# A change to a kernel

A Trainium2 kernel in raw Bass. Each change is traced through the code before it is run; then its result is given, and at the end why.

## The inputs

From the reference program:

~~~python
D_MODEL = 1024
BATCH = 1
SEQ = 512
DEPTH = 1
CHUNK = 64
Q_BLOCK = 128
FOX_HEADS = 8
FOX_HEAD_DIM = 64
FOX_WIDTH = FOX_HEADS * FOX_HEAD_DIM
DIFF_HEADS = 4
DIFF_HEAD_DIM = 64
DIFF_V_DIM = 2 * DIFF_HEAD_DIM
DIFF_WIDTH = DIFF_HEADS * DIFF_V_DIM
N_BRANCH = 2
IN_COLS = 3 * FOX_WIDTH + FOX_HEADS + 3 * DIFF_WIDTH + N_BRANCH * D_MODEL
N_GROUPS = 4
EXPERTS_PER_GROUP = 8
N_EXPERTS = N_GROUPS * EXPERTS_PER_GROUP
TOP_K_EXPERT = 2
D_EXPERT = D_MODEL // 2
MOE_BLOCK = 128
EPS = 1e-6
MIX_WIDTH = D_MODEL
NSA_WIDTH = MIX_WIDTH // 2
NSA_HEAD_DIM = 64
NSA_HEADS = NSA_WIDTH // NSA_HEAD_DIM
NSA_KV_HEADS = 2
NSA_GROUP = NSA_HEADS // NSA_KV_HEADS
NSA_KV_WIDTH = NSA_KV_HEADS * NSA_HEAD_DIM
CMP_STRIDE = 16
CMP_BLOCK = 2 * CMP_STRIDE
CMP_HIDDEN = 4 * NSA_HEAD_DIM
SEL_BLOCK = 64
N_SELECT = 16
WINDOW = 512
FORCED_SCORE = 1.0e4
MLSTM_WIDTH = MIX_WIDTH - NSA_WIDTH
MLSTM_HEADS = 4
MLSTM_V_DIM = MLSTM_WIDTH // MLSTM_HEADS
MLSTM_QK_DIM = MLSTM_V_DIM // 2
def setup_inputs(seed=0):
    out = dict(first_inputs(seed))
    for name, value in second_inputs(seed + 1).items():
        if name != "x":
            out[name + "_2"] = value
    return out
def setup_inputs(seed=0):
    import zlib
    import numpy as np
    out = dict(_drawn_inputs(seed))
    spreads = {}
    factors = {'lam_q1': 8.0,
     'g_subln': 2.99,
     'b_group': 6.534,
     'b_expert': 4.48,
     'g_final': 3.643,
     'cmp_pos_k_2': 64.0,
     'cmp_pos_v_2': 7.589,
     'conv_b_2': 6.98,
     'mlstm_norm_2': 3.799,
     'mix_norm_post_2': 3.595,
     'xattn_norm_pre_2': 4.37,
     'mem_norm_2': 2.757,
     'xattn_norm_post_2': 16.22,
     'ffn_norm_pre_2': 12.398,
     'ffn_norm_post_2': 24.637}
    for name, (base, spread) in spreads.items():
        noise = np.random.default_rng([zlib.crc32(name.encode()), seed]).standard_normal(out[name].shape)
        drawn = base * np.exp(spread * noise) if base else spread * noise
        out[name] = __import__('jax').numpy.asarray(drawn.astype(out[name].dtype))
    for name, factor in factors.items():
        out[name] = (out[name] * factor).astype(out[name].dtype)
    return out
~~~

## The kernel

This version passes the check below. Parts that the changes do not touch are left out, as marked.

~~~python
from contextlib import ExitStack
from itertools import chain
import numpy as np
import concourse.bass as bass
from concourse import mybir
F32 = mybir.dt.float32
FR = mybir.dt.float32r
U32 = mybir.dt.uint32
ALU = mybir.AluOpType
ACT = mybir.ActivationFunctionType
AX = mybir.AxisListType.X
NEG = -1.0e30
EPS = 1e-6
LAM_INIT = 0.8 - 0.6
CAP = 64
# ... lines 16 to 30 left out
CCOL = {"ident": (0, 128), "causal": (128, 256), "ones": (256, 384)}
# ... lines 32 to 81 left out
def build(nc, io):
    with ExitStack() as ctx:
        S = Signals(nc, ctx)
# ... lines 85 to 124 left out
        def thirds(ap, k):
            return ap.rearrange("p (k n) -> p k n", k=k)
        ident, ones = C("ident"), C("ones")
# ... lines 128 to 143 left out
        def scaled_free(nm, t):
            n = len(STAGED.get(nm, (halves, [TQ]))[0])
            return [("turned", nm, t - n, 1)] if t >= n else []
        def gained(nm, t, half):
# ... lines 148 to 163 left out
        def dense(job, name, c0, n, kc=8, k0=0, mode="F", group=None, at=None):
            e = len(entries) if at is None else at
            if mode == "F":
                step = min(n, 2048 // kc // 128 * 128)
                parts = [(slice(0, kc), slice(c, c + step)) for c in range(0, n, step)]
            else:
                step = 2048 // n
                parts = [(slice(k, k + step), slice(0, n)) for k in range(0, kc, step)]
            jobs[job] = [len(pieces) + m for m in range(len(parts))]
            for m, (ks, cs) in enumerate(parts):
                pieces.append((e, ks, cs, m == len(parts) - 1, group))
# ... lines 175 to 194 left out
        after = {n: moe_end + i for i, n in enumerate(("mk0", "nq", "cs", "mk1", "mqk", "ck", "wn", "mv", "cv"))}
# ... lines 196 to 240 left out
        def piece(p):
            e, ks, cs, _, _ = pieces[p]
            kc, n = ks.stop - ks.start, cs.stop - cs.start
# ... lines 244 to 259 left out
        rows = carve(10240, 1024)
        first_squares = carve(9216, 1024)
        frow, ftmp = rows[0:8, 0:512], rows[0:8, 512:1024]
        fz, zr = carve(8192, 1024)[0:8, 0:512], carve(8192, 1024)[0:8, 512:1024]
        diag = C("causal").rearrange("p (o n) -> p o n", o=1).broadcast_to([128, 4, 128])
# ... lines 265 to 315 left out
        XG = [carve(1024 * i, 1024) for i in range(2)]
        YO = halves
        XTF, HCOL = carve(2048, 1024).rearrange("p (k m n) -> p k m n", k=8, m=2), thirds(tq[:, 0:256], 4)
# ... lines 319 to 321 left out
        gain_moe = sb("gain_moe", 8)[:, :]
# ... lines 323 to 353 left out
        def row_of(ap, n, m):
            return ap[:, 0:n].rearrange("p (o n) -> p o n", o=1).broadcast_to([128, m, n])
# ... lines 356 to 399 left out
        r_z = zero_t[0:4, :].broadcast_to([4, 512])
# ... lines 401 to 421 left out
        def program(live):
# ... lines 423 to 426 left out
            def take(*key, hold=False, banks=None):
                banks = banks or pool[0]
                n = turn.get(banks, 0)
                while banks[n % len(banks)] in held:
                    n += 1
                turn[banks] = n + 1
                b = banks[n % len(banks)]
                if holder[b] is not None:
                    for w in pe_at(("free",) + holder[b]):
                        te.wait_ge(*w)
                holder[b], where[key] = key, b
                if hold:
                    held.add(b)
                return PS[b]
            def give(*key):
                held.discard(where[key])
            def bank(*key):
                return PS[where[key]]
# ... lines 445 to 486 left out
            def ve_lead_to(p):
                while led[0] <= p:
                    n = led[0]
                    led[0] += 1
                    e, ks, cs, last, _ = pieces[n]
# ... lines 492 to 494 left out
                    ve.tensor_tensor(lo, loaded(e)[:, ks, cs], hi.bitcast(F32), ALU.subtract).then_inc(
                        *ve_done("weights low", ("low", n), *([("entry used", e)] if last else [])))
            def se_lead_to(p):
                while led[1] <= p:
                    n = led[1]
                    led[1] += 1
                    e, ks, cs, _, _ = pieces[n]
# ... lines 502 to 504 left out
                    se.copy(hi, loaded(e)[:, ks, cs]).then_inc(*se_done("weights high", ("high", n)))
# ... lines 506 to 512 left out
            def beats_F(job, x, kc, n=512, banks=None):
                c = 0
                for p in jobs[job]:
                    hi, lo = piece(p)
                    for m in range(per_piece(job)):
# ... lines 518 to 520 left out
                        ms = slice(128 * m, 128 * m + 128)
# ... lines 522 to 530 left out
            def beats_C(job, x, banks=None):
                for i, p in enumerate(jobs[job]):
                    hi, lo = piece(p)
                    for t in range(4):
# ... lines 535 to 537 left out
                        ts = slice(128 * t, 128 * t + 128)
# ... lines 539 to 577 left out
            def pe_T(job, x, after=(), nt=4, tick=no_tick, early=None, behind=None):
# ... lines 579 to 581 left out
                for i, p in enumerate(names):
# ... lines 583 to 586 left out
                    for t in range(nt):
# ... lines 588 to 590 left out
                        ts = slice(128 * t, 128 * t + 128)
# ... lines 592 to 647 left out
            def pe_norm(nm, what, t, half=0):
                if what == "flip":
# ... lines 650 to 652 left out
                    for k in range(4):
                        kk = 4 * half + k
                        it = te.transpose(ps[:, 128 * k:128 * k + 128], scaled(nm, t)[:, 128 * kk:128 * kk + 128],
                                          ident)
                    it.then_inc(*pe_done("tiles turned", ("turned", nm, t, half)))
            def se_norm(nm, src3, nt, dst, what, t, half=0):
# ... lines 659 to 670 left out
                elif what == "flip":
                    for w in se_at(("gained", nm, t, half)):
                        se.wait_ge(*w)
                    se.copy(dst[0][:, 4 * half:4 * half + 4, 128 * t:128 * t + 128],
                            thirds(gained(nm, t, half), 4)).then_inc(
# ... lines 676 to 691 left out
            def ve_gain(nm, t, half):
                a, _ = PCOL[nm]
                gain = par[:, a + 4 * half:a + 4 * half + 4].rearrange("p (k o) -> p k o", o=1)\
                    .broadcast_to([128, 4, 128])
                for w in ve_at(("turned", nm, t, half), ("par",), *gained_free(nm, t, half)):
                    ve.wait_ge(*w)
                ve.tensor_tensor(thirds(gained(nm, t, half), 4), thirds(bank("norm", nm, t, half)[:, :], 4), gain,
                                 ALU.mult).then_inc(
                    *ve_done("tiles gained", ("gained", nm, t, half), ("free", "norm", nm, t, half)))
            def ve_norm_low(nm, dst, t):
# ... lines 702 to 704 left out
                ve.tensor_tensor(lo, thirds(gained(nm, t, 1), 4), hi.bitcast(F32), ALU.subtract).then_inc(
# ... lines 706 to 733 left out
            def ge_norm(nm, dst, what, t, half=0):
                if what == "flip" and half == 0:
# ... lines 736 to 738 left out
                    ge.tensor_tensor(lo, thirds(gained(nm, t, 0), 4), hi.bitcast(F32), ALU.subtract).then_inc(
                        *ge_done("tokens low by pool", ("normlow", nm, t, 0)))
            def pe_entry(nm, job, x, flips=(), tick=no_tick, stage=None):
                for half in range(2):
                    ts = slice(256 * half, 256 * half + 256)
                    for w in pe_at(*[("normlow", nm, t, h) for t in (2 * half, 2 * half + 1) for h in range(2)]):
                        te.wait_ge(*w)
                    for c in range(len(jobs[job]) * per_piece(job)):
# ... lines 747 to 749 left out
                        ms = slice(128 * m, 128 * m + 128)
# ... lines 751 to 786 left out
            def pe_turn(key, sc, chunks):
# ... lines 788 to 790 left out
                for n, (o, w_) in enumerate(chunks):
                    it = te.transpose(ps[0:w_, 128 * n:128 * n + 128], sc[:, o:o + w_], ident)
                it.then_inc(*pe_done("scores turned", ("turned",) + key))
            def se_turn(key, pt, chunks, freed):
                w_, m = chunks[0][1], 128 * len(chunks)
                for w in se_at(("turned",) + key, *freed):
                    se.wait_ge(*w)
                se.copy(pt[0:w_, 0:m], bank(*key)[0:w_, 0:m]).then_inc(
                    *se_done("turned copies", ("pt",) + key, ("free",) + key))
# ... lines 800 to 820 left out
            def ve_head_table(h, key, roots):
                ve.tensor_tensor(thirds(head_scratch[key][:, 512:1024], 4),
                                 ident.rearrange("p (o n) -> p o n", o=1).broadcast_to([128, 4, 128]),
                                 roots.rearrange("p (k o) -> p k o", o=1).broadcast_to([128, 4, 128]),
                                 ALU.mult).then_inc(*ve_done("head roots", ("headroots", key, h)))
            def ve_head(h, key, what, gain):
# ... lines 827 to 834 left out
                elif what == "times":
                    for w in ve_at(("headspread", key, h)):
                        ve.wait_ge(*w)
                    vstep(ve.scalar_tensor_tensor(o2, bank("head spread", key, h)[:, :], gain, o2, ALU.mult, ALU.mult),
# ... lines 839 to 848 left out
            def pe_row(key, h, row, heads):
                ps = take("row", key, h)
                mm(ps[:, :], ident[0:heads, h:h + 1].broadcast_to([heads, 128]), row, True, True).then_inc(
                    *pe_done("rows", ("row", key, h)))
# ... lines 853 to 857 left out
            def ge_row(key, h, tab):
                for w in ge_at(("rowed", key, h)):
                    ge.wait_ge(*w)
                ge.tensor_tensor(thirds(tab[1], 4), thirds(tab[0], 4), diag, ALU.add).then_inc(
                    *ge_done("masked rows", ("masked", key, h)))
# ... lines 863 to 883 left out
            def split8(key, part=slice(0, 8)):
                return [("lo8", key, c) for c in range(8)[part]]
            def sp_start():
# ... lines 887 to 903 left out
                sp.dma_start(io["vd"].rearrange("h (a e) n -> (h a) e n", e=8),
                             vr.rearrange("p (o n) -> p o n", o=1).broadcast_to([128, 8, 1024])).then_inc(
                    *sp_done("bias rows stored", ("vd",), by=16))
# ... lines 907 to 911 left out
            def ve_start():
# ... lines 913 to 932 left out
                ve.tensor_copy(thirds(rlx, 8), rl.rearrange("p (h o) -> p h o", o=1)
                               .broadcast_to([33, 8, 16])).then_inc(*ve_done("biases repeated", ("rlx",)))
# ... lines 935 to 960 left out
            EARLY = [("rows",), ("forget",), ("forget sum",), ("lambda",)]
            def pe_early(what):
                if what == "rows":
                    for half in range(2):
# ... lines 965 to 967 left out
                        mm(ps[:, :], rlx, oh[:, 512 * half:512 * half + 512], True, True).then_inc(
                            *pe_done("rows", ("vrow", half)))
# ... lines 970 to 983 left out
            def se_early(what):
                if what == "rows":
# ... lines 986 to 998 left out
            def ve_early(what):
                if what == "rows":
# ... lines 1001 to 1049 left out
            def pe_diff():
# ... lines 1051 to 1055 left out
                for part, u in steps(16, 2, 3, True):
# ... lines 1057 to 1061 left out
                    if part == "A":
                        for m in range(2):
                            ps = take("ds", u, m)
                            r = slice(64 * m, 64 * m + 64)
# ... lines 1066 to 1081 left out
            def ve_diff():
# ... lines 1083 to 1085 left out
                for part, u in steps(16, 2, 3, True):
# ... lines 1087 to 1091 left out
                    if part == "B":
                        for m in range(2):
                            sc = SR1[(2 * u + m) % 4]
                            for w in ve_at(("ds", u, m), *([("turned", "dt", u - 2)] if m == 0 and u > 1 else [])):
# ... lines 1096 to 1201 left out
            def pe_fox():
# ... lines 1203 to 1209 left out
                for part, u in steps(16, 2, 3, True):
# ... lines 1211 to 1216 left out
                    if part == "A":
                        for m in range(2):
                            ps = take("fs", u, m)
                            r = slice(64 * m, 64 * m + 64)
# ... lines 1221 to 1244 left out
            def ve_fox():
# ... lines 1246 to 1249 left out
                for part, u in steps(16, 2, 3, True):
# ... lines 1251 to 1257 left out
                    if part == "B":
                        for m in range(2):
# ... lines 1260 to 1263 left out
                            for w in ve_at(("fs", u, m), ("masked", "f", 2 * p + m),
                                           *([("turned", "ft", u - 3, m)] if u > 2 else [])):
# ... lines 1266 to 1330 left out
            def pe_gates():
                pe_F("gb0", H2, 8)
                for half, which in BRANCHES:
                    pe_F(f"p{which}{half}", fox2 if which == "a" else diff2, 4,
                         split8("O", slice(0, 4) if which == "a" else slice(4, 8)))
# ... lines 1336 to 1395 left out
            def pe_turn_x(t, half):
# ... lines 1397 to 1399 left out
                for k in range(4):
                    kk = 4 * half + k
                    it = te.transpose(ps[:, 128 * k:128 * k + 128], X3[:, t, 128 * kk:128 * kk + 128], ident)
                it.then_inc(*pe_done("tiles turned", ("xturned", t, half)))
# ... lines 1404 to 1418 left out
            def pe_wo():
                pe_T("wo0", Y2, early=[split8("y", slice(0, 4)), split8("y", slice(4, 8))])
# ... lines 1421 to 1442 left out
            def ve_wo():
                walk_T(ve_lead, "wo0", lambda t: ve_add_wo(0, t))
                gain = Pm("g_moe").rearrange("p (k o) -> p k o", o=1).broadcast_to([128, 8, 36])
# ... lines 1446 to 1455 left out
                ve.tensor_tensor(thirds(w36p, 8)[:, :, 0:36], thirds(w36, 8), gain, ALU.mult).then_inc(
                    *ve_done("router weights gained", ("w36g",)))
# ... lines 1458 to 1460 left out
            def ge_wo():
                for w in ge_at(*S.ends("gates"), ("logits", 0), ("logits", 1)):
                    ge.wait_ge(*w)
                for i in range(2):
                    ge.memset(XG[i], 0.0).then_inc(*ge_done("gather places cleared", ("cleared", i)))
            def sp_first():
# ... lines 1467 to 1480 left out
                for c in range(8):
                    a, _ = PCOL["g_moe"]
                    src = bass.AP(io["par"].tensor, io["par"].offset + a + c, [[8 * NPAR, 16], [NPAR, 8]])
                    sp.dma_start(gain_moe[16 * c:16 * c + 16, :], src, allow_slow_non_contiguous=True).then_inc(
                        *sp_done("expert gains", ("gain_moe",), by=16))
# ... lines 1486 to 1490 left out
            def pe_logit_tiles(j):
                ps = take("logit tiles", j)
                for w in pe_at(("logit rows", j)):
                    te.wait_ge(*w)
                te.transpose(ps[:, 0:128], logit_rows[:, j, :], ident).then_inc(
                    *pe_done("tiles turned", ("logit tiles", j)))
# ... lines 1497 to 1522 left out
            def se_store_rows(half, t):
                cs = slice(512 * half, 512 * half + 512)
                for w in se_at(("xadd", half, t)):
                    se.wait_ge(*w)
                se.dma_start(hd[128 * t:128 * t + 128, cs], X3[:, t, cs]).then_inc(
                    *se_done(f"rows stored {half} {t}", ("stored", half, t), by=16))
# ... lines 1529 to 1557 left out
            def ve_onehot(dst, src, mx, n, mn):
                io_b = row_of(iotam, n, 4)
                vstep(ve.tensor_tensor(dst, src, mx.broadcast_to([128, 4, n]), ALU.is_equal))
                vstep(ve.tensor_tensor(dst, dst, io_b, ALU.mult))
                vstep(ve.tensor_reduce(mn, dst, AX, ALU.min))
                vstep(ve.tensor_tensor(dst, io_b, mn.broadcast_to([128, 4, n]), ALU.is_equal))
# ... lines 1564 to 1568 left out
            def ve_logit_rows(j):
                for w in ve_at(("logits", j)):
                    ve.wait_ge(*w)
                ve.tensor_copy(logit_rows[:, j, :], bank("logits", j)[:, 0:128]).then_inc(
                    *ve_done("vector copies", ("logit rows", j), ("free", "logits", j)))
# ... lines 1574 to 1581 left out
                          *([("free", "logit tiles", j)] if m else []))
            def ve_router():
# ... lines 1584 to 1616 left out
                vstep(ve.tensor_tensor(O8, row_of(iotam, 32, 8), e8.broadcast_to([128, 8, 32]), ALU.is_equal))
                vstep(ve.tensor_tensor(Cn[:, 0:4, :], O1, O2, ALU.add), ("Cn",))
                for w in range(2):
                    ve.tensor_tensor(B8[:, :, w, :], O8, vals_r[w].broadcast_to([128, 8, 32]), ALU.mult)
                ve.tensor_tensor(gx, L[:, :, 0:4], gm.broadcast_to([128, 4, 4]), ALU.subtract).then_inc(
# ... lines 1622 to 1629 left out
                vstep(ve.tensor_tensor(R8r, row_of(iota, CAP, 8), rk8.broadcast_to([128, 8, CAP]), ALU.is_equal),
                      ("R8",))
                vstep(ve.tensor_copy(cnt, counts[:, 4, :]), ("free", "ranks"))
                of_tile = norm_small["g_moe"][1].rearrange("p (t o) -> p t o", o=1).broadcast_to([128, 4, 32])
# ... lines 1634 to 1657 left out
            def ge_gather(b, x_sem, after):
                for w in ge_at(*after):
                    ge.wait_ge(*w)
                out = XG[b % 2][0:CAP, :] if b >= 32 else XG[b // 2 % 2][CAP * (b % 2):CAP * (b % 2) + CAP, :]
                ge.indirect_dma_start(out=out, out_offset=None, in_=hd,
                                      in_offset=bass.IndirectOffsetOnAxis(ap=places(b, 0), axis=0),
                                      bounds_check=511, oob_is_err=False).then_inc(
                    *ge_done(f"{x_sem}rows in place {b % 2 if b >= 32 else b % 4}", ("rows", b), by=16))
            def x_pe_rows(b, take_, sig):
                for half in range(2):
                    ps = take_("xt", b, half)
                    for w in pe_at(("rows scaled", b)):
                        te.wait_ge(*w)
                    for k in range(4):
                        kk = 4 * half + k
                        it = te.transpose(ps[:, CAP * k:CAP * k + CAP], XG[b % 2][0:CAP, 128 * kk:128 * kk + 128],
                                          ident[0:CAP, 0:CAP])
                    it.then_inc(*pe_done(f"{sig}rows turned", ("xt", b, half)))
            def x_ve_rows(b, sig, after):
                ga = PCOL["g_moe"][0]
                xt = thirds(XT[b % 2][:, 0:8 * CAP], 8)
                for w in ve_at(("rows", b)):
                    ve.wait_ge(*w)
                ve.tensor_scalar(XG[b % 2][0:CAP, :], XG[b % 2][0:CAP, :], rsx[0:CAP, b - 32:b - 31], None,
                                 ALU.mult).then_inc(*ve_done(f"{sig}rows scaled", ("rows scaled", b)))
                for half in range(2):
                    gain = par[:, ga + 4 * half:ga + 4 * half + 4].rearrange("p (k o) -> p k o", o=1)\
                        .broadcast_to([128, 4, CAP])
                    for w in ve_at(("xt", b, half), *after):
                        ve.wait_ge(*w)
                    ve.tensor_tensor(xt[:, 4 * half:4 * half + 4, :], thirds(bank("xt", b, half)[:, 0:4 * CAP], 4),
                                     gain, ALU.mult).then_inc(
                        *ve_done(f"{sig}rows gained", ("xd", b, half), ("free", "xt", b, half)))
            def x_pe_up(b, take_, sig, W, ready, used):
                xt = thirds(XT[b % 2][:, 0:8 * CAP], 8)
                for w in range(2):
                    ps = take_("up", b, w)
                    for s in pe_at(("xd", b, 0), ("xd", b, 1), ready[w]):
                        te.wait_ge(*s)
                    for c in range(4):
                        for k in range(8):
                            it = mm(ps[:, c * CAP:(c + 1) * CAP], W[w][:, k, 128 * c:128 * c + 128], xt[:, k, :],
                                    k == 0, k == 7)
                    it.then_inc(*pe_done(f"{sig}expert products", ("up", b, w), used[w]))
            def x_se_up(b, sig, after):
                m = 4 * CAP
                for w in se_at(("up", b, 0), *after):
                    se.wait_ge(*w)
                se.activation(HID[b % 2][:, 0:m], bank("up", b, 0)[:, 0:m], ACT.Silu).then_inc(
                    *se_done(f"{sig}gates", ("silu", b), ("free", "up", b, 0)))
            def x_ve_up(b, sig, after):
                m = 4 * CAP
                for w in ve_at(("silu", b), ("up", b, 1), *after):
                    ve.wait_ge(*w)
                ve.tensor_tensor(HDT[b % 2][:, 0:m], HID[b % 2][:, 0:m], bank("up", b, 1)[:, 0:m], ALU.mult).then_inc(
                    *ve_done(f"{sig}hidden", ("hid", b), ("free", "up", b, 1)))
            def x_pe_down(b, take_, sig, W, ready, used):
                h = HDT[b % 2]
                for half in range(2):
                    ps = take_("down", b, half)
                    for s in pe_at(("hid", b), ready):
                        te.wait_ge(*s)
                    for k in range(4):
                        it = mm(ps[0:CAP, :], h[:, k * CAP:(k + 1) * CAP], W[:, k, 512 * half:512 * half + 512],
                                k == 0, k == 3)
                    it.then_inc(*pe_done(f"{sig}expert rows", ("down", b, half), *([used] if half else [])))
            def x_se_down(b, sig, after):
                for w in se_at(("down", b, 0), *after):
                    se.wait_ge(*w)
                se.copy(YO[b % 2][0:CAP, 0:512], bank("down", b, 0)[0:CAP, :]).then_inc(
                    *se_done(f"{sig}scalar copies", ("y", b, 0), ("free", "down", b, 0)))
            def x_ve_down(b, sig, after):
                for w in ve_at(("down", b, 1), *after):
                    ve.wait_ge(*w)
                ve.tensor_copy(YO[b % 2][0:CAP, 512:1024], bank("down", b, 1)[0:CAP, :]).then_inc(
                    *ve_done(f"{sig}vector copies", ("y", b, 1), ("free", "down", b, 1)))
            def ge_scatter(b, sig):
                for w in ge_at(("y", b, 0), ("y", b, 1)):
                    ge.wait_ge(*w)
                ge.indirect_dma_start(out=yd, out_offset=bass.IndirectOffsetOnAxis(ap=places(b, 1), axis=0),
                                      in_=YO[b % 2][0:CAP, :], in_offset=None, bounds_check=1023,
                                      oob_is_err=False).then_inc(
# ... lines 1740 to 1745 stand in the diff
                    for w in pe_at(("rows", 2 * m), ("rows", 2 * m + 1)):
                        te.wait_ge(*w)
                    for k in range(4 * half, 4 * half + 4):
                        it = te.transpose(ps[:, 128 * (k % 4):128 * (k % 4) + 128], XG[m % 2][:, k:1024:8], ident)
                    it.then_inc(*pe_done("rows turned", ("ert", m, half)))
            def ve_rows(m):
                for half in range(2):
                    ks = slice(4 * half, 4 * half + 4)
                    gain = gain_moe[:, ks].rearrange("p (k o) -> p k o", o=1).broadcast_to([128, 4, 2 * CAP])
                    for w in ve_at(("ert", m, half), ("gain_moe",), *([("up", 2 * m - 1, 1)] if m else [])):
                        ve.wait_ge(*w)
                    ve.tensor_tensor(XTF[:, ks, :, :].rearrange("p k m n -> p k (m n)"),
                                     thirds(bank("ert", m, half)[:, :], 4), gain, ALU.mult).then_inc(
                        *ve_done("rows gained", ("xgain", m, half), ("free", "ert", m, half)))
            def pe_up(b):
                for w in range(2):
                    e = entry_of(b, w)
                    W = thirds(loaded(e), 8)
                    ps = take("up", b, w)
# ... lines 1765 to 1771 stand in the diff
                                    W[:, k, 256 * half:256 * half + 256], k == 0, k == 7)
                    it.then_inc(*pe_done("expert products", ("up", b, w), ("entry used", e)))
            def se_hidden(b):
                for w in se_at(("up", b, 0), ("rsc",), *([("hid", b - 1)] if b else [])):
                    se.wait_ge(*w)
                se.activation(GATE, bank("up", b, 0)[:, 0:256], ACT.Silu, scale=rsc[:, b:b + 1]).then_inc(
                    *se_done("gates", ("silu", b), ("free", "up", b, 0)))
            def ve_hidden(b):
                for w in ve_at(("silu", b), ("up", b, 1), *([("hturn", b - 1)] if b else [])):
                    ve.wait_ge(*w)
                ve.scalar_tensor_tensor(HROW, bank("up", b, 1)[:, 0:256], rsc[:, b:b + 1], GATE, ALU.mult,
                                        ALU.mult).then_inc(
                    *ve_done("hidden", ("hid", b), ("free", "up", b, 1)))
            def pe_turn_hidden(b):
                ps = take("hturn", b)
                for s in pe_at(("hid", b)):
                    te.wait_ge(*s)
                for k in range(4):
                    for half in range(2):
                        a = CAP * half
                        it = mm(ps[a:a + CAP, CAP * k:CAP * k + CAP], HROW[a:a + CAP, k:256:4],
                                ident[a:a + CAP, a:a + CAP], True, True)
                it.then_inc(*pe_done("hidden turned", ("hturn", b)))
            def se_turned(b):
                for w in se_at(("hturn", b), *([("down", b - 1)] if b else [])):
                    se.wait_ge(*w)
                se.copy(HCOL, thirds(bank("hturn", b)[:, 0:4 * CAP], 4)).then_inc(
                    *se_done("hidden columns", ("hcol", b), ("free", "hturn", b)))
            def pe_down(b):
                e = entry_of(b, 2)
                W = thirds(loaded(e), 4)
                ps = take("down", b)
                for s in pe_at(("hcol", b), ("load", e)):
                    te.wait_ge(*s)
                for k in range(4):
                    for half in range(2):
                        it = mm(ps[CAP * half:CAP * half + CAP, :], HCOL[:, k, :],
                                W[:, k, 512 * half:512 * half + 512], k == 0, k == 3)
                it.then_inc(*pe_done("expert products", ("down", b), ("entry used", e)))
            def se_down(b):
                for w in se_at(("down", b), *([("out", b - 2)] if b > 1 else [])):
                    se.wait_ge(*w)
                se.copy(YO[b % 2][0:CAP, 0:512], bank("down", b)[0:CAP, :]).then_inc(
                    *se_done("scalar copies", ("y", b, 0), ("free", "down", b)))
            def ve_down(b):
                for w in ve_at(("down", b), *([("out", b - 2)] if b > 1 else [])):
                    ve.wait_ge(*w)
# ... lines 1819 to 1825 stand in the diff
                    if b < 31 and b % 2:
                        pe_rows((b + 1) // 2)
                    if b:
                        pe_down(b - 1)
                    if b < 32:
                        pe_turn_hidden(b)
                    if b == 23:
                        ps = take("extra idx")
                        for w in pe_at(("BX",)):
                            te.wait_ge(*w)
                        for n in range(8):
                            mm(ps[0:CAP, 0:2 * NEX], R8r[:, n, :], BX[:, n, :, :], n == 0, n == 7)
                        ps = take("extra roots")
                        for n in range(8):
                            it = mm(ps[0:CAP, 0:NEX], R8[:, n, :], q8[:, n, 0:NEX], n == 0, n == 7)
                        it.then_inc(*pe_done("ranks", ("extra sum",)))
                    if b == 29:
                        pe_memory()
                S.close("pe", "experts")
            def pe_memory():
                for t in range(2):
                    for half in range(2):
                        ps = take("norm", "mem", t, half)
                        for w in pe_at(("normed", "mem", t)):
                            te.wait_ge(*w)
                        for k in range(4):
                            kk = 4 * half + k
                            it = te.transpose(ps[:, 128 * k:128 * k + 128], memt[:, t, 128 * kk:128 * kk + 128], ident)
                        it.then_inc(*pe_done("tiles turned", ("turned", "mem", t, half)))
            def se_memory():
                ssq, rstd = norm_small["mem"]
                for w in se_at(("memt",), ("eps",)):
                    se.wait_ge(*w)
                se.activation(mem_squares[:, 0, :], memt[:, 0, :], ACT.Square, accum_out=ssq[:, 0:1])
                sstep(se.activation(mem_squares[:, 1, :], memt[:, 1, :], ACT.Square, accum_out=ssq[:, 1:2]))
                se.activation(rstd[:, 0:2], ssq[:, 0:2], ACT.Sqrt, bias=eps_t, scale=1.0 / 1024.0).then_inc(
                    *se_done("roots", ("root", "mem")))
            def ve_memory_scale():
                _, rstd = norm_small["mem"]
                for w in ve_at(("root", "mem")):
                    ve.wait_ge(*w)
                vstep(ve.reciprocal(rstd[:, 0:2], rstd[:, 0:2]))
                for t in range(2):
                    ve.tensor_scalar(memt[:, t, :], memt[:, t, :], rstd[:, t:t + 1], None, ALU.mult).then_inc(
                        *ve_done("tiles scaled", ("normed", "mem", t)))
            def ve_memory_gain():
                for t in range(2):
                    for half in range(2):
                        a = PCOL["mem"][0] + 4 * half
                        gain = par[:, a:a + 4].rearrange("p (k o) -> p k o", o=1).broadcast_to([128, 4, 128])
                        for w in ve_at(("turned", "mem", t, half)):
                            ve.wait_ge(*w)
                        ve.tensor_tensor(memT[:, 4 * half:4 * half + 4, 128 * t:128 * t + 128],
                                         thirds(bank("norm", "mem", t, half)[:, :], 4), gain, ALU.mult).then_inc(
# ... lines 1880 to 1886 stand in the diff
                    if b < 31 and b % 2:
                        ve_rows((b + 1) // 2)
                    if b:
                        ve_down(b - 1)
                    if 2 <= b < 22 or b == 24:
                        go(places_, 1)
                    if b == 28:
                        ve_memory_scale()
                    elif b == 30:
                        ve_memory_gain()
                S.close("ve", "experts")
            def se_experts():
                for b in range(33):
                    if b < 32:
                        se_hidden(b)
                    if b:
                        se_down(b - 1)
                    if b < 32:
                        se_turned(b)
                    if b == 27:
                        se_memory()
                S.close("se", "experts")
            def ge_experts():
                for w in ge_at(("idx",), *STORED, ("cleared", 0), ("cleared", 1)):
                    ge.wait_ge(*w)
                for b in range(4):
                    ge_gather(b, "", [])
                for b in range(33):
                    if b < 28:
                        ge_gather(b + 4, "", [("ert", b // 2, 0), ("ert", b // 2, 1)])
                    if b:
                        ge_scatter(b - 1, "")
            def sp_experts():
                for b in range(32):
                    sp_used(entry_of(b, 0), entry_of(b, 1))
                    if b:
                        sp_used(entry_of(b - 1, 2))
                    if b == 25:
                        for w in sp_at(("extra idx",)):
                            sp.wait_ge(*w)
                        sp.dma_start(memt, io["mem"].rearrange("(t p) n -> p t n", p=128)).then_inc(
                            *sp_done("memory", ("memt",), by=16))
                sp_used(entry_of(31, 2))
            def ve_extra_places():
                vstep(ve.tensor_scalar(ex, cnt, CAP + 0.5, None, ALU.is_ge))
                for m in range(2, NLIM + 1):
                    vstep(ve.tensor_scalar(t32, cnt, CAP * m + 0.5, None, ALU.is_ge))
                    vstep(ve.tensor_tensor(ex, ex, t32, ALU.add))
                yield True
                vstep(ve.memset(t32, 0.0))
                vstep(ve.tensor_tensor_scan(cin, ex, t32, 0.0, ALU.add, ALU.add))
                vstep(ve.tensor_tensor(exs, cin, ex, ALU.subtract))
                for j in range(NEX):
                    vstep(ve.tensor_scalar(t32, cin, j + 0.5, None, ALU.is_lt))
                    vstep(ve.tensor_reduce(eid[:, j:j + 1], t32, AX, ALU.add))
                    yield True
                vstep(ve.tensor_scalar(eid[:, 0:NEX], eid[:, 0:NEX], 31.0, None, ALU.min))
                vstep(ve.tensor_copy(eid[:, NEX:NEX + 1], cin[:, 31:32]))
                vstep(ve.tensor_copy(eidu[:, :], eid))
                yield True
                exb = exs.rearrange("p (o n) -> p o n", o=1).broadcast_to([128, 8, 32])
                vstep(ve.tensor_tensor(q8, O8, exb, ALU.mult))
                vstep(ve.tensor_reduce(xs8, q8, AX, ALU.add))
                vstep(ve.tensor_scalar(bb8, rk8, CAP - 0.5, None, ALU.is_ge))
                vstep(ve.tensor_copy(tb8, bb8))
                yield True
                for m in range(2, NLIM + 1):
                    vstep(ve.tensor_scalar(t8, rk8, CAP * m - 0.5, None, ALU.is_ge))
                    vstep(ve.tensor_tensor(bb8, bb8, t8, ALU.add))
                yield True
                vstep(ve.tensor_scalar(rr8, bb8, -float(CAP), None, ALU.mult))
                vstep(ve.tensor_tensor(rr8, rr8, rk8, ALU.add))
                vstep(ve.tensor_tensor(bb8, bb8, xs8, ALU.add))
                vstep(ve.tensor_tensor(bb8, bb8, tb8, ALU.mult))
                vstep(ve.tensor_scalar(bb8, bb8, -1.0, None, ALU.add))
                for w in ve_at(("idx sum",)):
                    ve.wait_ge(*w)
                vstep(ve.tensor_tensor(R8r, row_of(iota, CAP, 8), rr8.broadcast_to([128, 8, CAP]), ALU.is_equal))
                vstep(ve.tensor_tensor(OX, row_of(iota, NEX, 8), bb8.broadcast_to([128, 8, NEX]), ALU.is_equal))
                of_tile = norm_small["g_moe"][1].rearrange("p (t o) -> p t o", o=1).broadcast_to([128, 4, NEX])
                for w in range(2):
                    ve.tensor_tensor(q8[:, 4 * w:4 * w + 4, 0:NEX], OX[:, 4 * w:4 * w + 4, :], of_tile, ALU.mult)
                ve.tensor_tensor(BX[:, :, 0, :], OX, vals_r[0].broadcast_to([128, 8, NEX]), ALU.mult)
                vstep(ve.tensor_tensor(BX[:, :, 1, :], OX, vals_r[1].broadcast_to([128, 8, NEX]), ALU.mult), ("BX",))
# ... lines 1971 to 1973 left out
                vstep(ve.tensor_copy(rsx[0:CAP, :], bank("extra roots")[0:CAP, 0:NEX]), ("free", "extra roots"))
# ... lines 1975 to 2020 left out
            def ge_extra():
                def body(b):
                    ge_gather(b, "x ", [("xt", b - 2, 1)] if b > 33 else [])
                    ge_scatter(b, "x ")
                    if b == NBLK - 1:
                        for w in ge_at(("out", b - 1), ("out", b)):
                            ge.wait_ge(*w)
                        ge.memset(XG[0][0:1, 0:1], 0.0).then_inc(*ge_done("x rows all out", ("xall",)))
# ... lines 2029 to 2043 left out
            def sp_combine():
                for w in sp_at(*S.ends("experts"), *ROWS_OUT):
                    sp.wait_ge(*w)
                for t in range(4):
                    sp.dma_start(G2[t], yd[256 * t:256 * t + 256, :].rearrange("(p k) n -> p (k n)", k=2)).then_inc(
                        *sp_done(f"expert rows back {t}", ("ldy", t), by=16))
                    if t == 1:
                        sp.dma_start(gfin, io["g_final"].partition_broadcast(128)).then_inc(
                            *sp_done("final gain", ("gfin",), by=16))
# ... lines 2053 to 2170 left out
            def pe_keys(c, p, m, used):
                hi, lo = piece(p)
                ms = slice(128 * m, 128 * m + 128)
# ... lines 2174 to 2179 left out
            def pe_values():
                for t in range(4):
                    ts = slice(128 * t, 128 * t + 128)
# ... lines 2183 to 2218 left out
            def se_wall():
                for w in se_at(("wgt",), ("wif",), ("turned", "mix_pre", 3, 1), ("normlow", "mix_pre", 3, 0),
# ... lines 2221 to 2225 left out
            def ve_wall():
                none = zero_t.rearrange("p (a o) -> p a o", a=1)
                for w in ve_at(("turned", "mix_pre", 3, 1), ("normlow", "mix_pre", 3, 0)):
                    ve.wait_ge(*w)
                for wall in walls:
                    for (_, a), (b, _) in zip(WALL, WALL[1:]):
                        ve.tensor_copy(wall[:, :, a:b], none.broadcast_to([128, 8, b - a]))
# ... lines 2233 to 2273 left out
            def pe_project_nsa():
# ... lines 2275 to 2306 left out
                for t in range(4):
                    it = te.transpose(ps[:, 24 * (3 - t):24 * (3 - t) + 24], gsig[:, 128 * t:128 * t + 128], ident[0:24, 0:24])
                it.then_inc(*pe_done("scores turned", ("gat",)))
# ... lines 2310 to 2312 left out
                for n in range(2):
                    for t in range(4):
                        it = te.transpose(ps[:, 16 * n + 4 * t:16 * n + 4 * t + 4],
                                          (r_c, r_d)[n][:, 128 * t:128 * t + 128], ident[0:4, 0:4])
                it.then_inc(*pe_done("scores turned", ("mcol",)))
                S.close("pe", "nsa in")
            def ve_project_nsa():
# ... lines 2320 to 2323 left out
                def windows(kv):
                    pa0 = PCOL[("pos_k", "pos_v")[kv]][0]
                    pos = par[:, pa0:pa0 + 16].rearrange("p (j o) -> p j o", o=1).broadcast_to([128, 16, 31])
# ... lines 2327 to 2428 left out
            def head_rows(k):
                return slice(64 * k, 64 * k + 64)
# ... lines 2431 to 2441 left out
            def pe_nsa():
# ... lines 2443 to 2446 left out
                for part, u in nsa_steps(("A", "C", "beat", "E")):
# ... lines 2448 to 2464 left out
                    elif part == "C":
                        sc = nsa_scores(u)
                        for n, turns in enumerate(nsa_turns(u)):
# ... lines 2468 to 2470 left out
                            for m, (k, o) in enumerate(turns):
                                it = te.transpose(ps[:, 128 * m:128 * m + 128], sc[k][:, o:o + 128], ident)
                            it.then_inc(*pe_done("scores turned", ("turned", "nt", u, n)))
# ... lines 2474 to 2497 left out
            def ve_compressed(u, part):
# ... lines 2499 to 2501 left out
                def of_groups(a):
                    return a.rearrange("p (k o) -> p k o", o=1).broadcast_to([128, 8, 31])
# ... lines 2504 to 2526 left out
            def ve_nsa():
# ... lines 2528 to 2533 left out
                for part, u in nsa_steps(("B", "N", "beat", "E")):
# ... lines 2535 to 2539 left out
                    if part == "B":
                        for w in ve_at(("ns", u), *([("U", p)] if br == 0 else []),
                                       *([("turned", "nt", u - 4, len(nsa_turns(u - 4)) - 1)] if u > 3 else [])):
# ... lines 2543 to 2576 left out
            def se_nsa():
# ... lines 2578 to 2580 left out
                for part, u in nsa_steps(("C", "B", "beat", "E")):
# ... lines 2582 to 2597 left out
                    elif part == "C":
                        at = 0
                        for n, turns in enumerate(nsa_turns(u)):
                            m = 128 * len(turns)
                            for w in se_at(("turned", "nt", u, n), *([("mixed", "nt", u - 2)] if u > 1 else [])):
                                se.wait_ge(*w)
                            se.copy(NPT[u % 2][:, at:at + m], bank("nt", u, n)[:, 0:m]).then_inc(
                                *se_done("turned copies", ("pt", "nt", u, n), ("free", "nt", u, n)))
# ... lines 2606 to 2636 left out
            def pe_ml():
# ... lines 2638 to 2640 left out
                for part, u in steps(16, 3, 4):
# ... lines 2642 to 2648 left out
                    r = slice(64 * (h % 2), 64 * (h % 2) + 64)
# ... lines 2650 to 2686 left out
            def se_ml():
# ... lines 2688 to 2690 left out
                for part, u in steps(16, 3, 4):
# ... lines 2692 to 2701 left out
                    elif part == "B":
                        for w in se_at(("masked", "m", h), *([("turned", "mt", u - 5)] if u > 4 else [])):
# ... lines 2704 to 2770 left out
            def sp_gain(nm, after):
                for w in sp_at(*after):
                    sp.wait_ge(*w)
                sp.dma_start(gpost, io[nm].partition_broadcast(128)).then_inc(
                    *sp_done("row gains", ("gain", nm), by=16))
            def pe_post(job, key, tick):
                early = [split8(key, slice(0, 4)), split8(key, slice(4, 8))]
                for half in range(2):
                    pe_T(f"{job}{half}", H2, tick=tick, early=early if half == 0 else [(), ()])
            def ve_rows_gain(job, nm, half, t):
                c = slice(512 * half, 512 * half + 512)
                for w in ve_at(("psq", nm, 4 * half + t), ("gain", nm)):
                    ve.wait_ge(*w)
                ve.tensor_tensor(ypost[:, t, c], bank(f"{job}{half}", t)[:, :], gpost[:, c], ALU.mult).then_inc(
                    *ve_done("rows times gains", ("y", nm, half, t), ("free", f"{job}{half}", t)))
# ... lines 2786 to 2849 left out
            LAST_TURNS = (slice(0, 3), slice(3, 4), slice(4, 6), slice(6, 8))
# ... lines 2851 to 2918 left out
            def ve_cross():
                def gain(t):
# ... lines 2921 to 2923 left out
                gain(0)
                gain(1)
# ... lines 2926 to 2930 left out
                gain(2)
                ve_lead_to(jobs["xkv2"][1])
                gain(3)
# ... lines 2934 to 3058 left out
            def se_xa():
# ... lines 3060 to 3062 left out
                for part, u in steps(16, 3, 4):
# ... lines 3064 to 3075 left out
                    if part == "B":
                        for w in se_at(("max", "xs", u), *([("turned", "xt", u - 5)] if u > 4 else [])):
# ... lines 3078 to 3098 left out
            def ve_xo():
# ... lines 3100 to 3108 left out
                def gain(t):
# ... lines 3110 to 3112 left out
                gain(0)
                gain(1)
# ... lines 3115 to 3119 left out
                gain(2)
# ... lines 3121 to 3124 left out
                gain(3)
# ... lines 3126 to 3183 left out
            def sp_ffn():
                for w in sp_at(*S.ends("ffn in")):
                    sp.wait_ge(*w)
                sp.dma_start(gffn, io["ffn_post"].partition_broadcast(128)).then_inc(
                    *sp_done("feed-forward gains", ("gain", "ffn_post"), by=16))
# ... lines 3189 to 3200 left out
            def pe_ffn():
# ... lines 3202 to 3209 left out
                for c in range(6):
                    ah, al = split_a(c)
                    for m, p in enumerate(jobs[f"fd{c}"]):
# ... lines 3213 to 3215 left out
                        for t in range(4):
                            ts = slice(128 * t, 128 * t + 128)
                            for half in range(2):
                                hs = slice(512 * half, 512 * half + 512)
# ... lines 3220 to 3226 left out
            def ve_ffn():
# ... lines 3228 to 3241 left out
                for t in range(4):
                    for half in range(2):
                        hs = slice(512 * half, 512 * half + 512)
                        for w in ve_at(("psq", "ffn_post", 4 * half + t), ("gain", "ffn_post")):
                            ve.wait_ge(*w)
                        ve.tensor_tensor(yffn[:, t, hs], bank("ffn", t, half)[:, :], gffn[:, hs], ALU.mult).then_inc(
                            *ve_done("rows times gains", ("y", "ffn_post", t, half)))
# ... lines 3249 to 3381 left out
        S.table, S.live = S.fresh, True
# ... lines 3383 to 3427 left out
def host_arrays(inp):
    g = {k: np.asarray(v) for k, v in inp.items()}
    con, rcon, sel, db, bucket = constants()
    def rows(a):
# ... lines 3432 to 3436 left out
    par = np.concatenate([
        cols(g["g_mix"]), cols(g["b_gate"]), cols(g["g_subln"]), cols(g["g_moe"]), cols(g["mix_norm_pre_2"]),
        cols(g["xattn_norm_pre_2"]), cols(g["mem_norm_2"]), cols(g["ffn_norm_pre_2"]), cols(g["mlstm_norm_2"]),
        cols(g["conv_b_2"]), cw, cols(g["cmp_pos_k_2"]), cols(g["cmp_pos_v_2"]), rows(g["b_fgate"]), rows(gb2[0]),
        rows(gb2[1])], 1)
# ... lines 3442 to 3475 left out
~~~

## The check

Each version is built for the chip and then run in the instruction-level simulator with its race detector on. The run must end, and the outputs must be finite and agree with the reference within bounds. A version can fail by a data race, a semaphore race, a deadlock, NaN or inf, wrong values, a read of memory that it has not written, or a refusal by the build. The simulator fills memory that was never written with NaN and refuses most reads of bytes that still belong to an earlier tile.

## Change 1, to the kernel above

~~~diff
--- before.py
+++ after.py
@@ -1740,6 +1740,28 @@
                     *ge_done(f"{sig}rows out {b % 2}", ("out", b), by=16))
             def entry_of(b, w):
                 return jobs[("w1", "w3", "w2")[w]][b]
+            def pe_first_rows():
+                for e in range(2):
+                    a = CAP * e
+                    for half in range(2):
+                        ps = take("ert", 0, half, e)
+                        for w in pe_at(("rows", e)):
+                            te.wait_ge(*w)
+                        for k in range(4 * half, 4 * half + 4):
+                            c = CAP * (k % 4)
+                            it = te.transpose(ps[:, c:c + CAP], XG[0][a:a + CAP, k:1024:8], ident[a:a + CAP, a:a + CAP])
+                        it.then_inc(*pe_done("rows turned", ("ert", 0, half, e), *([("ert", 0, half)] if e else [])))
+            def ve_first_rows():
+                for e in range(2):
+                    for half in range(2):
+                        ks = slice(4 * half, 4 * half + 4)
+                        gain = gain_moe[:, ks].rearrange("p (k o) -> p k o", o=1).broadcast_to([128, 4, CAP])
+                        for w in ve_at(("ert", 0, half, e), ("gain_moe",)):
+                            ve.wait_ge(*w)
+                        ve.tensor_tensor(XTF[:, ks, e, :], thirds(bank("ert", 0, half, e)[:, 0:4 * CAP], 4),
+                                         gain, ALU.mult).then_inc(
+                            *ve_done("rows gained", ("xgain", e, half, "first"), ("free", "ert", 0, half, e),
+                                     *([("xgain", 0, half)] if e else [])))
             def pe_rows(m):
                 for half in range(2):
                     ps = take("ert", m, half)
@@ -1765,7 +1787,7 @@
                     for s in pe_at(("load", e)):
                         te.wait_ge(*s)
                     for k in range(8):
-                        for s in pe_at(("xgain", b // 2, k // 4)):
+                        for s in pe_at(("xgain", b // 2, k // 4) if b > 1 else ("xgain", b, k // 4, "first")):
                             te.wait_ge(*s)
                         for half in range(2):
                             it = mm(ps[CAP * half:CAP * half + CAP, 0:256], XTF[:, k, b % 2, :],
@@ -1819,7 +1841,7 @@
                 ve.tensor_copy(YO[b % 2][0:CAP, 512:1024], bank("down", b)[CAP:2 * CAP, :]).then_inc(
                     *ve_done("vector copies", ("y", b, 1), ("free", "down", b)))
             def pe_experts():
-                pe_rows(0)
+                pe_first_rows()
                 for b in range(33):
                     if b < 32:
                         pe_up(b)
@@ -1880,7 +1902,7 @@
                             *ve_done("tiles gained", ("memory", t, half), ("free", "norm", "mem", t, half)))
             def ve_experts():
                 places_ = ve_extra_places()
-                ve_rows(0)
+                ve_first_rows()
                 for b in range(33):
                     if b < 32:
                         ve_hidden(b)
~~~

### Trace

1. Hunks, in order.
 - Hunk 1 adds `pe_first_rows` and `ve_first_rows`. They touch `XG[0]`, `ident`, four PSUM banks keyed `("ert", 0, half, e)`, `XTF`, `gain_moe`, and the signals "rows turned" and "rows gained".
 - Hunk 2 changes the wait in `pe_up`: for b = 0 and 1 it names `("xgain", b, k // 4, "first")`.
 - Hunk 3 replaces `pe_rows(0)` by `pe_first_rows()`.
 - Hunk 4 replaces `ve_rows(0)` by `ve_first_rows()`.

2. Operands of the new transposes. `XG[0][a:a + CAP, k:1024:8]` has 64 partitions and 1024/8 = 128 columns, so the output is [128, 64]. With k % 4 = 0..3, `c` is 0, 64, 128, 192, and `ps[:, c:c + CAP]` fits the 512-column bank. For e = 1 the data start at partition 64 and the identity is `ident[64:128, 64:128]`, the diagonal block, which is again an identity on the same partitions. The Trainium skill's TensorE page requires row tile positions at 0/32/64/96 that match the operands' start partitions; 0 and 64 satisfy it. The output starts at partition 0 and covers 128. The input and identity tensors are the same two that `pe_rows` gives to `te.transpose`, so the operand types do not change.

3. Do the two row tiles collide in PSUM? e = 0 uses rows 0-63 of the array and e = 1 uses rows 64-127, and the skill's PSUM page says different row tiles must not write one bank at the same time. Each (e, half) calls `take("ert", 0, half, e)`. `take` sets `turn[banks] = n + 1`, so the e = 0, half = 1 group and the e = 1, half = 0 group get neighbouring, different turns. If a short rotation did return to an e = 0 bank, `te.wait_ge` on `("free",) + holder[b]` would hold PE until VectorE had read it. Inside one bank all four transposes use one row tile. No collision is found.

4. Values. The old transpose for k put slot e's row n at column 64·e + n of k's 128 columns, and `ve_rows` wrote that to `XTF[:, k, e, n]`. The new one puts row n of slot e at column 64·(k % 4) + n of its own bank. `thirds(bank(...)[:, 0:4 * CAP], 4)` is [128, 4, 64], `XTF[:, ks, e, :]` is [128, 4, 64], and gain is `gain_moe[:, ks]` broadcast to [128, 4, 64]. Every element reaches the same place with the same factor. All 256 columns read are written by the four transposes.

5. Are the gathered rows complete when read? `ge_gather` for b = 0 writes `XG[0][0:64]`, and for b = 1 `XG[0][64:128]`. Their completion names are "rows in place 0" and "rows in place 1", each `by=16`. The transposes for e wait for `("rows", e)` and read only that half. A gather of e = 1 still in flight writes the other partitions. Rows skipped by the bounds check hold zeros, because `ge_experts` waits for `("cleared", 0)` and `("cleared", 1)` first. The DMA page's warning about two transfers sharing a semaphore does not apply: gather 4, the next on "rows in place 0", comes later (step 6).

6. Can gathers 4 and 5 overwrite `XG[0]` too early? They target `XG[4 // 2 % 2]` = `XG[0]`, rows 0-63 and 64-127. Both wait for `("ert", 0, 0)` and `("ert", 0, 1)`, since b // 2 = 0 for b = 0 and b = 1. Those names are now attached only when e = 1, to the last transposes of each half. The e = 0 groups stand ahead of them on PE, and the TensorE page says MATMULs complete in program order. Both names therefore cover all four groups. Gather 4 also cannot share its semaphore with an unconsumed gather 0, because PE passed the wait on `("rows", 0)` before. This closes on `*([("ert", 0, half)] if e else [])`.

7. Signals on VectorE. `ve_first_rows` runs e = 0 half 0, e = 0 half 1, e = 1 half 0, e = 1 half 1, and increments "rows gained" four times from one engine. `pe_up(0)` waits for `("xgain", 0, 0, "first")` at k = 0..3 and `("xgain", 0, 1, "first")` at k = 4..7. `pe_up(1)` waits for the e = 1 names. `pe_up(2)` and later wait for `("xgain", 1, ...)`, from `ve_rows(1)`. The four-part key `("xgain", 1, half, "first")` differs from the three-part `("xgain", 1, half)`, so they do not alias. Each bank's `("free", "ert", 0, half, e)` matches its `take` key.

8. New concurrency: VectorE may write `XTF[:, ks, 1, :]` while `pe_up(0)` reads `XTF[:, k, 0, :]`. `XTF` is [128, 8, 2, 64] from `"p (k m n) -> p k m n"` with m = 2. For any k the reads cover elements 128k to 128k + 63 and the writes 128k + 64 to 128k + 127. Would an overlap appear at the edges? At k = 3 the read ends at 447 and the write begins at 448. The bytes are disjoint. A comparison by bounding range would be another matter, but these are distinct access patterns with exact strides.

9. Reuse of `XTF`. `ve_rows(1)` runs at b = 1 after `ve_hidden(1)` and waits for `("up", 1, 1)`, the last matmul of `pe_up(1)`. By PE order both slots' reads are finished. At m = 15 the wait is `("up", 29, 1)`, unchanged. For the first write, the dropped dependence is on `("rows", 1)` only; gather 0 itself follows the waits on `("idx",)` and `*STORED`, so the earlier users of that region are ordered by the same chain as before.

10. Deadlock. PE issues four "ert" groups, then `pe_up(0)`: two banks, then the hidden turn. VectorE issues the four gains before `ve_hidden(0)`. A gain for e = 0 needs only gather 0 and `gain_moe`; a transpose for e = 1 may need a bank that an earlier phase or an e = 0 gain frees, and neither waits for e = 1. Gathers 0-3 are all issued with an empty `after` list before `ge_gather(4)` waits for the "ert" names. There is no cycle.

11. Bank rotation afterwards. Two extra turns shift all later assignments from the same pool by two. Within the experts the sequence of takes after the first group is unchanged, so the distance between a bank's users is unchanged once the first rotation has passed. Middle trip b = 15 still has `pe_up(15)`, `pe_rows(8)`, `pe_down(14)`, `pe_turn_hidden(15)`; the last, b = 32, has only `pe_down(31)`. The definition of `pool` and some later phases with their own banks are left out; every reuse through `take` still waits for its holder's free signal.

12. VectorE's new instruction has one PSUM tensor input and one SBUF input, both starting at partition 0. That obeys the PSUM page's limit of one tensor input from PSUM and raises no two-SBUF-quadrant case.

13. Weighing. The riskiest new access is the write of `XTF[:, ks, 1, :]` beside `pe_up(0)`; it is closed by the disjoint m index and the per-slot "first" waits. The gather reuse closes on the e = 1 "ert" names. What remains uncertain is the unseen bank pools of later phases. The forecast is that the version passes.

Verdict before the run: it passes the check (chance of passing: 87 in 100).

### Result

The version passed the check.

## Why change 1 passed

A near version failed with a data race:

~~~text
PsumBankConflict: PSUM bank conflict (core 0): PE WRITE(ps7) and the earlier DVE READ(ps7) both use PSUM bank 7, partitions 0-31, and nothing orders them: the earlier instruction is DVE instruction #556 and engine PE is only synchronized with DVE instructions through #548.
Prior Instruction I-11581 : DVE TensorTensor wait:S[expert_gains]>=128 out=[dt.float32@arenaf_set+6144:[[16448, 128], [128, 4], [1, 64]]] in=[dt.float32@ps7_set:[[512, 128], [128, 4], [1, 64]], dt.float32@gain_moe_set:[[8, 128], [1, 4], [0, 64]]] op=AluOpType.mult  update:S[rows_gained]++1
[cut]
~~~

From that version to this one:

~~~diff
--- before.py
+++ after.py
@@ -1745,9 +1745,9 @@
                     a = CAP * e
                     for half in range(2):
-                        ps = bank("ert", 0, half) if e else take("ert", 0, half)
+                        ps = take("ert", 0, half, e)
                         for w in pe_at(("rows", e)):
                             te.wait_ge(*w)
                         for k in range(4 * half, 4 * half + 4):
-                            c = 128 * (k % 4) + a
+                            c = CAP * (k % 4)
                             it = te.transpose(ps[:, c:c + CAP], XG[0][a:a + CAP, k:1024:8], ident[a:a + CAP, a:a + CAP])
                         it.then_inc(*pe_done("rows turned", ("ert", 0, half, e), *([("ert", 0, half)] if e else [])))
@@ -1759,8 +1759,8 @@
                         for w in ve_at(("ert", 0, half, e), ("gain_moe",)):
                             ve.wait_ge(*w)
-                        ve.tensor_tensor(XTF[:, ks, e, :], thirds(bank("ert", 0, half)[:, :], 4)[:, :, CAP * e:CAP * e + CAP],
+                        ve.tensor_tensor(XTF[:, ks, e, :], thirds(bank("ert", 0, half, e)[:, 0:4 * CAP], 4),
                                          gain, ALU.mult).then_inc(
-                            *ve_done("rows gained", ("xgain", e, half, "first"),
-                                     *([("xgain", 0, half), ("free", "ert", 0, half)] if e else [])))
+                            *ve_done("rows gained", ("xgain", e, half, "first"), ("free", "ert", 0, half, e),
+                                     *([("xgain", 0, half)] if e else [])))
             def pe_rows(m):
                 for half in range(2):
@@ -1788,5 +1788,5 @@
                         te.wait_ge(*s)
                     for k in range(8):
-                        for s in pe_at(("xgain", b // 2, k // 4) if b else ("xgain", 0, k // 4, "first")):
+                        for s in pe_at(("xgain", b // 2, k // 4) if b > 1 else ("xgain", b, k // 4, "first")):
                             te.wait_ge(*s)
                         for half in range(2):
~~~

The tightest place is PSUM. With the rows turned slot by slot, PE transposes slot 1 while VectorE may still be reading slot 0's result. The passing version keeps them apart with `ps = take("ert", 0, half, e)`: each slot and half takes its own turn in the rotation, and if that returns to a bank still recorded in `holder`, PE waits for its `("free",) + holder[b]` signal, which each gain now raises through `("free", "ert", 0, half, e)`.

The near version used `bank("ert", 0, half) if e else take("ert", 0, half)`. Slot 1 then wrote other columns of the bank slot 0 was in, and `bank` emits no wait; the free signal came only with e = 1. The message shows it: a DVE read of ps7 with shape `[128, 4], [1, 64]`, a slot-0 gain that starts at column 0, and a PE write to bank 7, with PE synchronized only through #548 while the read is #556. Disjoint columns do not help. The rule is on the PSUM page: two engines must not use one bank and quadrant at once, whatever the address.

The other risks close too: `XTF[:, ks, e, :]` differs by slot, `pe_up` waits on that slot's "first" names, and gathers 4 and 5, which refill `XG[0]`, wait on names raised by the e = 1 transposes.

On a chip. No chip run of this version is shown, and a pass in the simulator leaves that open.

The trace in hindsight. The forecast was right. Step 3 decided it, through `take` and the wait on the holder's free signal, with step 7 matching the free keys. It argued about two PE row tiles in one bank; the near version's failing pair was PE against VectorE, which the same lines cover. One statement is too wide: step 7 says that `pe_up(2)` and later wait for `("xgain", 1, ...)`, but by `b // 2` only `pe_up(2)` and `pe_up(3)` do, and later trips wait for the names of their own pair; the verdict does not depend on it. Step 11 rested on the left-out `pool` definition, and step 9 treated the earlier users of the region only by its chain of waits; this run passes with both, under the simulator only. Step 8's doubt over bounding ranges did not show in this run: the slot-1 write beside the slot-0 read raised no report.

To carry over. When one PSUM hand-off is split into pieces so that TensorE and VectorE overlap, give each piece its own bank or quadrant and free signal, or order the engines; disjoint columns of one bank and quadrant are still a conflict.
